# A change to a kernel

A Trainium2 kernel in Tile. Each change is traced through the code before it is run; then its result is given, and at the end why.

## The inputs

From the reference program:

~~~python
D_MODEL = 1024
BATCH = 1
SEQ = 256
DEPTH = 2
CTX_LEN = 256
GRID_W = 64
EPS = 1e-6
BR_WIDTH = D_MODEL // 2
N_BRANCH = 3
DA_SUB = 64
DA_VDIM = 2 * DA_SUB
DA_HEADS = BR_WIDTH // DA_VDIM
DA_QK = DA_HEADS * 2 * DA_SUB
BLOCK_Q = 128
ROPE_BASE = 10000.0
ROPE_NF = DA_SUB // 4
HY_WIDTH = BR_WIDTH
HY_SHORT = 3
HY_BANDS = 16
HY_EMB = 1 + 2 * HY_BANDS
HY_HIDDEN = 64
HY_TARGET = 1e-2
HY_FAST_DECAY = 0.3
HY_SLOW_DECAY = 1.5
HY_MIN_DECAY = math.log(HY_TARGET) / HY_SLOW_DECAY
HY_MAX_DECAY = math.log(HY_TARGET) / HY_FAST_DECAY
GM_WIDTH = BR_WIDTH
GM_GROUPS = 8
GM_CHUNK = 128
COL_K = 0
COL_V = COL_K + DA_QK
COL_Q = COL_V + BR_WIDTH
COL_GA = COL_Q + DA_QK
COL_HY = COL_GA + BR_WIDTH
COL_GB = COL_HY + 3 * HY_WIDTH
COL_GM = COL_GB + BR_WIDTH
COL_GC = COL_GM + 2 * GM_WIDTH
COL_MG = COL_GC + BR_WIDTH
COL_END = COL_MG + N_BRANCH * D_MODEL
DEPTH_2 = 1
HEAD_DIM = 64
ROPE_DIM = HEAD_DIM // 4
ROPE_THETA = 500000.0
NORM_EPS = 1e-6
ATTN_SCALE = HEAD_DIM ** -0.5
def setup_inputs(seed=0):
    out = dict(first_inputs(seed))
    for name, value in second_inputs(seed + 1).items():
        if name != "x":
            out[name + "_2"] = value
    return out
def setup_inputs(seed=0):
    import zlib
    import numpy as np
    out = dict(_drawn_inputs(seed))
    spreads = {}
    factors = {'ada_b': 2.77,
     'da_lambda': 6.628,
     'da_subln': 5.5,
     'hy_short_b': 3.892,
     'gm_ln_g': 8.0,
     'gm_ln_b': 8.0,
     'gm_bs': 3.044,
     'nsa_q_gain_2': 6.534,
     'nsa_kc_gain_2': 8.0,
     'nsa_ks_gain_2': 8.0,
     'nsa_kw_gain_2': 8.0,
     'nsa_pe_k_2': 8.0,
     'nsa_pe_v_2': 3.997,
     'moba_q_gain_2': 6.482,
     'moba_k_gain_2': 7.4,
     'g_ple_2': 3.849}
    for name, (base, spread) in spreads.items():
        noise = np.random.default_rng([zlib.crc32(name.encode()), seed]).standard_normal(out[name].shape)
        drawn = base * np.exp(spread * noise) if base else spread * noise
        out[name] = __import__('jax').numpy.asarray(drawn.astype(out[name].dtype))
    for name, factor in factors.items():
        out[name] = (out[name] * factor).astype(out[name].dtype)
    return out
~~~

## The kernel

This version passes the check below. Parts that the changes do not touch are left out, as marked.

~~~python
import math
from contextlib import ExitStack
import concourse.bass as bass
import concourse.tile as tile
from concourse import mybir
F32 = mybir.dt.float32
F32R = mybir.dt.float32r
I32 = mybir.dt.int32
AF = mybir.ActivationFunctionType
OP = mybir.AluOpType
AX = mybir.AxisListType
PSUM = bass.MemoryType.PSUM
EPS = 1e-6
NEG = -1.0e30
MAGIC = 12582912.0
INV2PI = 0.15915494309189535
C1 = 6.28125
C2 = 0.0019340515136718750
# ... lines 19 to 24 stand in the diff
        self.ctx, self.tc, self.nc, self.a, self.out = ctx, tc, tc.nc, a, out
        self._dbg = dbg
        self.n = 0
    def dbg(self, name, ap):
        if self._dbg is not None:
            self._dbg(name, ap)
    def nm(self, s):
        self.n += 1
        return f"{s}_{self.n}"
    def pool(self, name, bufs, psum=False, ctx=None):
        kw = dict(space=PSUM) if psum else {}
        return (ctx or self.ctx).enter_context(self.tc.tile_pool(name=name, bufs=bufs, **kw))
    def bank(self, w=512):
        return self.psm.tile([128, 512], F32, name=self.nm("pm"), tag="m")
    def gbank(self):
        return self.psg.tile([128, 512], F32, name=self.nm("pg"), tag="g")
    def tf(self, tag="tf"):
        return self.scr.tile([128, 512], F32, name=self.nm(tag), tag=tag, bufs=3 if tag == "tf" else 2)
    def col(self, n, tag="col"):
        return self.cols.tile([128, n], F32, name=self.nm(tag), tag=f"{tag}{n}")
    def mm(self, out, l, r, start=True, stop=True):
        self.nc.tensor.matmul(out, l, r, start=start, stop=stop)
# ... lines 47 to 49 left out
    def unit(self, ap, ku):
        nc = self.nc
        t = [p.tile([128, 1024], d, name=self.nm(n), tag=n)
             for p, d, n in ((self.wraw, F32, "raw"), (self.whi, F32R, "hi"), (self.wlo, F32R, "lo"))]
        n = ap.shape[-1]
        raw, hi, lo = [v[:, :n] for v in t]
        nc.sync.dma_start(raw, ap)
        nc.scalar.copy(hi, raw)
        nc.vector.tensor_tensor(lo, raw, hi.bitcast(F32), op=OP.subtract)
        return [v.rearrange("p (k c) -> p k c", k=ku) for v in (hi, lo)]
    def part_a(self, u, k0, f, op, T, o, first, last):
# ... lines 61 to 63 left out
        for k in range(ku):
            xh, xl = op(k0 + k)
            self.mm(o, hi[:, k, w], xh[:, :T], first and k == 0, False)
            self.mm(o, hi[:, k, w], xl[:, :T], False, False)
            self.mm(o, lo[:, k, w], xh[:, :T], False, last and k == ku - 1)
# ... lines 69 to 87 left out
    def part_b(self, u, k0, op, t, o, first, last, w=slice(0, 512)):
# ... lines 89 to 91 left out
        for k in range(ku):
            xh, xl = op(k0 + k)
            self.mm(o, xh[:, ts], hi[:, k, w], first and k == 0, False)
            self.mm(o, xh[:, ts], lo[:, k, w], False, False)
            self.mm(o, xl[:, ts], hi[:, k, w], False, last and k == ku - 1)
# ... lines 97 to 128 left out
    def hT_tile(self, xn, tcol, A, B, hTh, hTl):
        nc = self.nc
        for kh in range(2):
            ps = self.bank().rearrange("p (k t) -> p k t", k=4)
            for k in range(4):
                kk = kh * 4 + k
                nc.tensor.transpose(ps[:, k], xn[:, kk * 128:kk * 128 + 128], self.ident)
            tf = self.tf().rearrange("p (k t) -> p k t", k=4)
            if B is None:
                nc.vector.tensor_tensor(tf, ps, A[:, kh * 4:kh * 4 + 4].unsqueeze(2).to_broadcast([128, 4, 128]),
                                        op=OP.mult)
            else:
                for k in range(4):
                    kk = kh * 4 + k
                    nc.vector.tensor_scalar(tf[:, k], ps[:, k], A[:, kk:kk + 1], B[:, kk:kk + 1],
                                            op0=OP.mult, op1=OP.add)
            ks = slice(kh * 4, kh * 4 + 4)
            self.split(hTh[:, ks, tcol:tcol + 128], hTl[:, ks, tcol:tcol + 128], tf)
    def trans4(self, src, hi, lo):
        nc = self.nc
        ps = self.bank().rearrange("p (k t) -> p k t", k=4)
        for k in range(4):
            nc.tensor.transpose(ps[:, k], src[:, k * 128:k * 128 + 128], self.ident)
# ... lines 152 to 154 left out
            self.split(hi, lo, ps)
    def sin_red(self, out, a, n, shift=0.0, p=128):
        nc = self.nc
        k, r = self.tf()[:p, :n], self.tf()[:p, :n]
        if shift:
            nc.vector.tensor_scalar(r, a, shift, None, op0=OP.add)
            a = r
        nc.vector.tensor_scalar(k, a, INV2PI, MAGIC, op0=OP.mult, op1=OP.add)
        nc.vector.tensor_scalar(k, k, MAGIC, None, op0=OP.subtract)
        nc.vector.scalar_tensor_tensor(r, k, -C1, a, op0=OP.mult, op1=OP.add)
        nc.vector.scalar_tensor_tensor(r, k, -C2, r, op0=OP.mult, op1=OP.add)
        nc.vector.scalar_tensor_tensor(r, k, -C3, r, op0=OP.mult, op1=OP.add)
        nc.vector.tensor_scalar(r, r, PI_CLAMP, -PI_CLAMP, op0=OP.min, op1=OP.max)
        nc.scalar.activation(out, r, AF.Sin)
    def load_const(self, name, shape, dt=F32, pool=None, tag=None):
# ... lines 170 to 186 stand in the diff
        for q in range(4):
            self.mm(p2[:, q], rows[:, q * 128:q * 128 + 128], self.sel2)
        b = self.ada_b[:, l, ch * 4:ch * 4 + 4]
        nc.vector.tensor_tensor(self.mc[l][:, ch * 4:ch * 4 + 4, :], p2, b.unsqueeze(2).to_broadcast([128, 4, 2]),
                                op=OP.add)
    def mod_ab(self, l, kh):
        nc = self.nc
        ks = slice(kh * 4, kh * 4 + 4)
        for s in range(2):
            nc.vector.scalar_tensor_tensor(self.A[l][:, s, ks], self.mc[l][:, 8 + kh * 4:12 + kh * 4, s], 1.0,
                                           self.npre[:, l, ks], op0=OP.add, op1=OP.mult)
            nc.vector.tensor_copy(self.B[l][:, s, ks], self.mc[l][:, kh * 4:kh * 4 + 4, s])
    def gg_tile(self, l, s, g):
        nc = self.nc
        gc = self.col(8, "gcol")
        nc.vector.scalar_tensor_tensor(gc, self.mc[l][:, 16:24, s], 0.5, self.npost[:, l, :], op0=OP.mult, op1=OP.mult)
        for n in range(2):
            d = self.tf().rearrange("p (k t) -> p k t", k=4)
            nc.vector.tensor_tensor(d, self.ident.unsqueeze(1).to_broadcast([128, 4, 128]),
                                    gc[:, n * 4:n * 4 + 4].unsqueeze(2).to_broadcast([128, 4, 128]), op=OP.mult)
            ps = self.bank()
            self.mm(ps, self.ones, d.rearrange("p k t -> p (k t)"))
            nc.scalar.copy(g[:, n * 512:n * 512 + 512], ps)
    def filter_load(self, l):
        nc = self.nc
        f = self.filt
        s1, s2, s3, s4 = [self.slab(f"f{i}").rearrange("p a b -> p (a b)") for i in range(4)]
# ... lines 214 to 227 left out
        fc = f.tile([64, 4], F32, name=self.nm("ffc"), tag="ffc")
        nc.sync.dma_start(fc, self.a["hy_f_cols"][l])
        return w1, w2, w3, zT, hs, fc, eo, CS, dec, sqs
    def hyena_filter(self, l, ld):
# ... lines 232 to 235 left out
        for i, w in enumerate((w1, w2)):
            ps = self.bank()[:64, :256]
            self.mm(ps, w, src)
# ... lines 239 to 243 left out
        tcol = self.load_const("t0mask", [128, 2], pool=f)
        for t in range(2):
            h0 = self.bank()
            h1 = self.bank()
            self.mm(h0, src[:, t * 128:t * 128 + 128], w3[:, :512])
            self.mm(h1, src[:, t * 128:t * 128 + 128], w3[:, 512:])
# ... lines 250 to 257 left out
        for c in range(4):
            for t in range(2):
                self.mm(nps[:, 2 * c:2 * c + 2], sqs[:, t, c * 128:c * 128 + 128], self.ones[:, :2], t == 0, t == 1)
        ssq = self.col(4, "hss")
        nc.vector.tensor_copy(ssq, nps[:, :8].rearrange("p (c i) -> p c i", i=2)[:, :, 0])
        rr = f.tile([128, 4], F32, name=self.nm("rr"), tag="rr")
        self.rpow(rr, ssq)
        nc.vector.tensor_scalar(rr, rr, 1.0 / 256.0, None, op0=OP.mult)
        K = self.slab("hyK")
        for i in range(2):
            for fi in range(2):
                ps = self.bank()
                for t in range(2):
                    self.mm(ps, CS[:, t, i, fi * 128:fi * 128 + 128], eo[:, t, i], t == 0, t == 1)
                nc.scalar.copy(K[:, 2 * i + fi], ps)
        return K, rr
    def slab(self, name, dt=F32, T=None):
        return self.slabs.tile([128, 4, self.T], dt, name=self.nm(name), tag="slab")
    def short(self, ps, l, idx, o, nseg):
        nc = self.nc
        w = self.hsw[:, l]
        T = nseg * 256
        nc.scalar.activation(o, ps[:, :T], AF.Identity, bias=self.hsb[:, l, idx:idx + 1], scale=w[:, 1, idx:idx + 1])
        pv = ps[:, :T].rearrange("p (s t) -> p s t", s=nseg)
        ov = o.rearrange("p (s t) -> p s t", s=nseg)
        nc.vector.scalar_tensor_tensor(ov[:, :, 1:], pv[:, :, :255], w[:, 0, idx:idx + 1], ov[:, :, 1:],
                                       op0=OP.mult, op1=OP.add)
        nc.vector.scalar_tensor_tensor(ov[:, :, :255], pv[:, :, 1:], w[:, 2, idx:idx + 1], ov[:, :, :255],
                                       op0=OP.mult, op1=OP.add)
    def silu2(self, out, ps):
# ... lines 288 to 294 stand in the diff
        for name, idx in (("X1", 1), ("HV", 2), ("X0", 0)):
            bs = self.gemm_a(self.a["w_in"][l][W1CH[name]], op, T)
            s = self.slab("hy" + name)
            for b, f0, nf in bs:
                for i in range(nf):
                    f = f0 + i
                    self.short(b[:, i * T:i * T + T], l, idx * 4 + f, s[:, f, :T], nst)
# ... lines 302 to 310 stand in the diff
        nc = self.nc
        T = nst * 256
        C4 = self.C4
        PQ = []
        for s in range(nst):
            uT = self.slab("uT")
            for t in range(2):
                ps = self.bank().rearrange("p (k t) -> p k t", k=4)
                for f in range(4):
                    c0 = s * 256 + t * 128
                    nc.tensor.transpose(ps[:, f], u[:, f, c0:c0 + 128], self.ident)
                nc.scalar.copy(uT[:, t], ps.rearrange("p k t -> p (k t)"))
            pq = self.slab("pq")
            for fi in range(2):
                uc, uS = self.bank(), self.bank()
                for i, b in enumerate((uc, uS)):
                    for t in range(2):
                        self.mm(b, C4[:, t, i, fi * 128:fi * 128 + 128], uT[:, t], t == 0, t == 1)
# ... lines 329 to 339 left out
        for c in range(4):
            y = self.bank()
            for s in range(nst):
                for i in range(2):
                    for fi in range(2):
                        self.mm(y[:, s * 256:s * 256 + 256], PQ[s][:, 2 * i + fi, c * 128:c * 128 + 128],
                                C4[:, fi, i, :], i == 0 and fi == 0, i == 1 and fi == 1)
            t1 = self.tf()[:, :T]
            nc.scalar.activation(t1, y[:, :T], AF.Identity, bias=0.0, scale=rr[:, c:c + 1])
            nc.vector.scalar_tensor_tensor(t1, u[:, c, :T], self.hyb[:, l, c:c + 1], t1, op0=OP.mult, op1=OP.add)
            nc.vector.tensor_tensor(x0[:, c, :T], t1, x0[:, c, :T], op=OP.mult)
        return x0
    def rope1(self, out, ps, t):
# ... lines 353 to 355 left out
        cs = self.rope[:, t, 0].unsqueeze(1).to_broadcast([128, 8, 64])
        sn = self.rope[:, t, 1].rearrange("p (a h f) -> p a h f", a=2, h=2)
        tmp = self.tf()
        tv = tmp.rearrange("p (g a h f) -> p g a h f", g=8, a=2, h=2)
        nc.vector.tensor_tensor(out.rearrange("p (g d) -> p g d", g=8), ps.rearrange("p (g d) -> p g d", g=8), cs,
# ... lines 361 to 365 left out
    def qk_chunk(self, l, name, tiles, op, dst):
        nc = self.nc
        bs = self.gemm_b(self.a["w_in"][l][W1CH[name]], op, tiles)
        for t, b in zip(tiles, bs):
            r = self.tf()
            if t < 2:
                self.rope1(r, b, t)
# ... lines 373 to 375 left out
    def lam(self, l):
# ... lines 377 to 383 left out
        nc.vector.tensor_reduce(s, pr, axis=AX.X, op=OP.add)
        e = self.col(2, "lame")
        nc.scalar.activation(e, s, AF.Exp)
        li = 0.8 - 0.6 * math.exp(-0.3 * l)
        nl = self.c1.tile([128, 1], F32, name=self.nm("nlam"), tag=f"nlam{l}")
        nc.vector.tensor_tensor(nl, e[:, 1:2], e[:, 0:1], op=OP.subtract)
        nc.vector.tensor_scalar(nl, nl, li, None, op0=OP.subtract)
        sub = self.c1.tile([128, 1], F32, name=self.nm("sub"), tag=f"sub{l}")
# ... lines 392 to 394 left out
    def diff_tile(self, qt, kT, v, keys, qT, nl, yT):
# ... lines 396 to 401 left out
        for h in range(4):
# ... lines 403 to 405 left out
            p = self.att.tile([128, 2, 512], F32, name=self.nm("p"), tag="p")
            for m in range(2):
                r = slice(64 * m, 64 * m + 64)
                self.mm(sb[m][:, :KN], qT[r, h, qt * 128:qt * 128 + 128], kT[r, h, k0:k0 + KN])
                nc.vector.tensor_reduce(mx[:, m:m + 1], sb[m][:, :KN], axis=AX.X, op=OP.max)
# ... lines 411 to 423 left out
            for k in range(nk):
                nc.tensor.transpose(tp[:, k], w[:, k * 128:k * 128 + 128], self.ident)
            wT = self.att.tile([128, 4, 128], F32, name=self.nm("wT"), tag="wT")
            nc.scalar.copy(wT[:, :nk], tp[:, :nk])
            o = sb[1][:, :128]
            for k in range(nk):
                self.mm(o, wT[:, k], v[:, k0 // 128 + k, h * 128:h * 128 + 128], k == 0, k == nk - 1)
            jk = self.att.tile([128, 128], F32, name=self.nm("aj"), tag="aj")
# ... lines 432 to 440 left out
    def gmlp(self, l, tiles, op):
# ... lines 442 to 444 left out
        gsl = self.slab("gconst")
# ... lines 446 to 448 left out
            nc.sync.dma_start(lng[:, i], bass.AP(tensor=ap.tensor, offset=ap.offset + l * 512, ap=[[0, 128], [1, 512]]))
        wsT = gsl[:, 2:4].rearrange("p a (g q) -> p (a g) q", g=4)
        nc.sync.dma_start(wsT, self.a["gm_wsT"][l])
        v = self.slab("gv")
        bs = self.gemm_b(win[W1CH["GV"]], op, tiles)
        for t, b in zip(tiles, bs):
            sm = self.col(1, "gsm")
            vv = v[:, t]
            nc.scalar.activation(vv, b, AF.Gelu, accum_out=sm)
            mu = self.col(1, "gmu")
            nc.vector.tensor_scalar(mu, sm, -1.0 / 512.0, None, op0=OP.mult)
            nc.vector.tensor_scalar(vv, vv, mu, None, op0=OP.add)
            sv = self.col(1, "gsv")
            jk = self.tf()
            nc.scalar.activation(jk, vv, AF.Square, accum_out=sv)
# ... lines 464 to 473 stand in the diff
            self.mm(ps, wsT[:, g, :], v[:, :n, gs])
            nc.vector.scalar_tensor_tensor(u[:, :n, gs], ps, self.gbs[:, l, g:g + 1], u[:, :n, gs],
                                           op0=OP.add, op1=OP.mult)
        yT = self.slab("ycT")
        for t in tiles:
            self.trans4(u[:, t], yT[:, :, t * 128:t * 128 + 128], None)
        return yT
    def gate(self, ap, op, T, yT, sc):
        nc = self.nc
        gh, gl = self.slab("gh", F32R), self.slab("gl", F32R)
        for b, f0, nf in self.gemm_a(ap, op, T):
            fs = slice(f0, f0 + nf)
            g = self.tf("w")
            self.silu2(g, b)
# ... lines 488 to 491 left out
    def sel_chunk(self, ap, op, T):
        sel = self.slab("sel")
# ... lines 494 to 496 left out
    def up_chunk(self, ap, gop, T, sel, acc, outhl):
# ... lines 498 to 500 left out
        if first:
            acc = self.slab("acc")
# ... lines 503 to 506 left out
                                           op0=OP.add, op1=OP.mult)
            if first:
                continue
            nc.vector.tensor_tensor(acc[:, fs, :T], acc[:, fs, :T], t1, op=OP.add)
            if outhl is not None:
                self.split(outhl[0][:, fs, :T], outhl[1][:, fs, :T], acc[:, fs, :T])
        return acc
    def block1(self, x1):
        nc, a = self.nc, self.a
        self.mc = [self.c1.tile([128, 24, 2], F32, name=f"mc{l}") for l in range(2)]
        self.A = [self.c1.tile([128, 2, 8], F32, name=f"modA{l}") for l in range(2)]
        self.B = [self.c1.tile([128, 2, 8], F32, name=f"modB{l}") for l in range(2)]
        xin = [a["x"], a["ctx"]]
        xs = []
        for s in range(2):
# ... lines 522 to 529 stand in the diff
        nc.scalar.activation(th, c1, AF.Tanh, scale=0.5)
        nc.vector.tensor_scalar(th, th, 0.5, 0.5, op0=OP.mult, op1=OP.add)
        nc.vector.tensor_tensor(self.cs[:, :, 0:2], c1, th, op=OP.mult)
        for s in range(2):
            for t in range(2):
                r = self.row_rstd(xs[s][:, t])
                nc.vector.tensor_scalar(xs[s][:, t], xs[s][:, t], r, None, op0=OP.mult)
# ... lines 537 to 542 stand in the diff
            self.mod_ab(0, kh)
            for k in range(kh * 4, kh * 4 + 4):
                ps = self.gbank() if kh == 0 else self.bank()
                for s in range(2):
                    for t in range(2):
                        c0 = s * 256 + t * 128
                        nc.tensor.transpose(ps[:, c0:c0 + 128], xs[s][:, t, k * 128:k * 128 + 128], self.ident)
                tf = self.tf()
                for s in range(2):
                    sl = slice(s * 256, s * 256 + 256)
                    if s == 0:
                        nc.vector.tensor_scalar(tf[:, sl], ps[:, sl], self.A[0][:, s, k:k + 1],
                                                self.B[0][:, s, k:k + 1], op0=OP.mult, op1=OP.add)
                    else:
                        nc.scalar.activation(tf[:, sl], ps[:, sl], AF.Identity, bias=self.B[0][:, s, k:k + 1],
                                             scale=self.A[0][:, s, k:k + 1])
                self.split(hTh[:, k], hTl[:, k], tf)
        filt = self.hyena_filter(0, fl)
        def wide(s):
            return s.rearrange("p a b -> p (a b)").rearrange("p (t d) -> p t d", t=2)
        for l in range(2):
            nst = 2 if l == 0 else 1
            tiles = [0, 1, 2, 3][:2 * nst]
            T = 256 * nst
            def op(k, hTh=hTh, hTl=hTl):
                return hTh[:, k], hTl[:, k]
# ... lines 569 to 577 stand in the diff
            nl, sub = self.lam(l)
# ... lines 579 to 588 stand in the diff
            accs = [None, None]
            outs = []
            for bi, (gn, yT, sc) in ((1, ("GB", yb, 0.5)), (2, ("GC", yc, 0.5)), (0, ("GA", ya, sub))):
                gop = self.gate(win[W1CH[gn]], op, T, yT, sc)
                for n in range(2):
                    sel = self.sel_chunk(win[W1CH["MG"] + bi * 2 + n], op, T)
                    hl = None
                    if bi == 0:
# ... lines 597 to 605 stand in the diff
            ggs = self.slab("gg").rearrange("p a b -> p (a b)").rearrange("p (s n) -> p s n", s=2)
            for s in range(nst):
                self.gg_tile(l, s, ggs[:, s])
            raw0 = self.slab("raw0")
            ss = self.col(8, "oss")
            bs = self.gemm_b(a["w_out"][l, 0], oop, tiles)
            for t, b in zip(tiles, bs):
                nc.scalar.copy(raw0[:, t], b)
                jk = self.tf()
                nc.scalar.activation(jk, b, AF.Square, scale=1.0 / 64.0, accum_out=ss[:, 2 * t:2 * t + 1])
            bs = self.gemm_b(a["w_out"][l, 1], oop, tiles, "t")
            if l == 0:
                hTh = self.hT.tile([128, 8, 512], F32R, name="hTh1", tag="hTh")
                hTl = self.hT.tile([128, 8, 512], F32R, name="hTl1", tag="hTl")
                xr = [wide(self.slab("xr")) for _ in range(2)]
                for s in range(2):
                    nc.sync.dma_start(xr[s], xin[s].rearrange("(t p) d -> p t d", p=128))
                xw = wide(self.slab("xw"))
# ... lines 624 to 647 left out
    def rope_tables(self):
        nc = self.nc
        pos = self.load_const("pos", [128, 3], I32, pool=self.c2)
        invf = self.load_const("invf", [128, 8], pool=self.c2)
# ... lines 652 to 660 left out
        for dst, shift in ((self.c16, math.pi / 2), (self.s16, 0.0)):
# ... lines 662 to 665 left out
    def norm_rope(self, dst, src, gain, tc, H, P=128):
# ... lines 667 to 671 left out
        nc.vector.tensor_reduce(ss, sq.rearrange("p (h d) -> p h d", h=H), axis=AX.X, op=OP.add)
# ... lines 673 to 688 left out
        tm = self.scr.tile([128, 2, 8, 16], F32, name=self.nm("rt"), tag="rt")[:P, :, :H]
# ... lines 690 to 696 left out
    def soft_unit(self, t, mms, vs):
# ... lines 698 to 700 left out
        for dst, l, r in mms:
            self.mm(s[:, dst, :KN], l, r)
# ... lines 703 to 705 left out
        nc.vector.tensor_reduce(mx, s[:, :, :KN], axis=AX.X, op=OP.max)
        nb = self.col(2, "nb")
        nc.vector.tensor_scalar(nb, mx, -0.125, None, op0=OP.mult)
        p = self.att.tile([128, 2, 256], F32, name=self.nm("p"), tag="p")
# ... lines 710 to 713 left out
        for m in range(2):
            for k in range(t + 1):
                nc.tensor.transpose(tp[:, m, k], p[:, m, k * 128:k * 128 + 128], self.ident)
        wT = self.att.tile([128, 2, 2, 128], F32, name=self.nm("wT"), tag="wT")
# ... lines 718 to 721 left out
        for m in range(2):
            for k in range(t + 1):
                self.mm(o[:, m], wT[:, m, k], vs(m, k), k == 0, k == t)
        return o, rs
    def compress(self, ck, vbig):
        nc, a = self.nc, self.a
        X = self.slab("cX").rearrange("p a b -> p (a b)").rearrange("p (v g t) -> p v g t", v=2, g=2)
# ... lines 729 to 731 left out
        pe = self.load_const("pe", [128, 2, 16], pool=self.c2)
        FP = self.slab("cF").rearrange("p a b -> p (a b)").rearrange("p (v j r) -> p v j r", v=2, j=16)
# ... lines 734 to 739 left out
        sel32 = self.load_const("sel32", [128, 32], pool=self.c2)
        gm = self.load_const("gmask", [32, 2], pool=self.c2)
        vm = self.load_const("vmask", [128, 8], pool=self.c2)
        w2 = self.load_const("c_w2", [128, 2, 2, 64], pool=self.c2)
        res = []
        for v in range(2):
            hp = self.bank()[:, :256]
            for jq in range(4):
                w1 = self.slab("cw1")
                nc.sync.dma_start(w1, a["c_w1"][v, jq // 2][:, (jq % 2) * 4:(jq % 2) * 4 + 4])
                for jj in range(4):
                    j = jq * 4 + jj
                    q = 32 * (j % 4)
                    self.mm(hp[q:q + 32], FP[:, v, j, :], w1[:, jj, :], j < 4, j >= 12)
# ... lines 754 to 756 left out
            for i in range(2):
                self.mm(hT[:, i * 32:i * 32 + 32], rows[:, i * 128:i * 128 + 128], sel32)
            ha = self.scr.tile([128, 64], F32, name=self.nm("ha"), tag="ha", bufs=1)
            self.silu2(ha, hT)
            h4 = self.scr.tile([128, 2, 4, 32], F32, name=self.nm("h4"), tag="h4", bufs=1)
# ... lines 762 to 764 left out
            for i in range(2):
                self.mm(o, h4[:, i].rearrange("p b r -> p (b r)"), w2[:, v, i], i == 0, i == 1)
            res.append(o)
            if v == 0:
# ... lines 769 to 774 left out
                nc.tensor.transpose(tp, kb.rearrange("p g d -> p (g d)"), self.ident[:32, :32])
# ... lines 776 to 781 left out
    def cmp_tile(self, t, qT, gate, oc):
        nc = self.nc
        ps = self.bank()[:, :128]
        for i in range(4):
            self.mm(ps[:, i * 32:i * 32 + 32], qT[:, i, t * 128:t * 128 + 128], self.kcT)
        sh = [128, 8, 16]
        p = self.scr.tile([128, 8, 16], F32, name=self.nm("cp"), tag="cp", bufs=1)
# ... lines 789 to 791 left out
        nc.vector.tensor_reduce(mx, p, axis=AX.X, op=OP.max)
# ... lines 793 to 796 left out
        nc.vector.tensor_reduce(s, p, axis=AX.X, op=OP.add)
# ... lines 798 to 802 left out
        nc.tensor.transpose(tp, p.rearrange("p h c -> p (h c)"), self.ident)
        pT = self.scr.tile([128, 128], F32, name=self.nm("cpT"), tag="cpT", bufs=1)
        nc.scalar.copy(pT, tp)
        self.mm(oc, pT, self.vbig.rearrange("p h d -> p (h d)"))
        return cf
    def block2(self, x):
# ... lines 809 to 814 left out
        self.causal = self.load_const("causal", [128, 128], pool=self.c2)
        self.cmask = self.load_const("cmpmask", [128, 2, 2, 16], pool=self.c2)
        g2 = self.load_const("g_cols", [128, 3, 8], pool=self.c2)
        def new_hT(i):
            hh = self.hT.tile([128, 8, 256], F32R, name=self.nm("h2h"), tag="hTh")
            hl = self.hT.tile([128, 8, 256], F32R, name=self.nm("h2l"), tag="hTl")
            def tile_(t):
                r = self.row_rstd(x[:, t])
                xw = self.slab("xw2").rearrange("p a b -> p (a b)")
# ... lines 824 to 831 left out
        qT = self.slab("q2T")
# ... lines 833 to 840 left out
        for t in range(2):
# ... lines 842 to 846 left out
            for s in range(2):
                nc.tensor.transpose(tp[:, s], kn[:, s * 128:s * 128 + 128], self.ident)
# ... lines 849 to 867 left out
        ynh, ynl = self.slab("ynh", F32R), self.slab("ynl", F32R)
# ... lines 869 to 892 left out
        for nmx, gi in (("MQ", 4), ("MK", 5)):
            bs = self.gemm_b(w[W2CH[nmx]], op, [0, 1])
            d = self.slab("mT")
# ... lines 896 to 901 left out
        vm = self.slab("vm").rearrange("p (t a) b -> p t (a b)", t=2)
        for t in range(2):
            nc.scalar.copy(vm[:, t], bs[t])
        ymh, yml = self.slab("ymh", F32R), self.slab("yml", F32R)
# ... lines 906 to 921 left out
        for bi, (gh, gl) in enumerate(((ynh, ynl), (ymh, yml))):
            for n in range(2):
                hl = None
                if bi:
                    hl = (self.slab("o2h", F32R), self.slab("o2l", F32R))
# ... lines 927 to 942 left out
        phl = self.slab("pT", F32R)
# ... lines 944 to 946 left out
        ple = [self.slab("ple").rearrange("p a b -> p (a b)") for _ in range(2)]
# ... lines 948 to 956 left out
        for j in range(NJ):
# ... lines 958 to 961 left out
            ah = self.att.tile([128, 2, 256], F32R, name=self.nm("ah"), tag="p")
            al = self.att.tile([128, 2, 256], F32R, name=self.nm("al"), tag="wT")
# ... lines 964 to 984 left out
                nc.vector.scalar_tensor_tensor(o, th, 1.0, ple[t][:, ns], op0=OP.add, op1=OP.mult)
                nc.vector.tensor_tensor(o, o, x[:, t, ns], op=OP.add)
                nc.sync.dma_start(self.out.rearrange("(t p) d -> t p d", p=128)[t][:, ns], o)
    def phase_pools(self, es, tag, T, hT, raw, hi, lo, slabs, g, m):
        def P(n, bufs, psum=False):
            return self.pool(tag + n, bufs, psum, es)
        self.scr = P("scr", 2)
        self.att = P("att", 2)
        self.cols = P("cols", 3)
        self.hT = P("hT", hT)
        self.wraw, self.whi, self.wlo = P("wraw", raw), P("whi", hi), P("wlo", lo)
        self.slabs = P("slabs", slabs)
        self.T = T
        self.psg, self.psm = P("psg", g, True), P("psm", m, True)
# ... lines 999 to 1005 stand in the diff
        nc.vector.memset(self.mhalf, -0.5)
        x1 = self.const.tile([128, 2, 1024], F32, name="x1")
        with ExitStack() as es:
# ... lines 1009 to 1024 stand in the diff
            self.phase_pools(es, "b", 256, 1, 4, 7, 7, 15, 4, 4)
            self.block2(x1)
def prepare(inp):
    import numpy as np
    f32 = np.float32
    def c(v):
        return np.ascontiguousarray(v)
    def chunks(w, cols=512):
        K, N = w.shape[-2:]
        v = w.reshape(w.shape[:-2] + (K // 256, 2, 128, N // cols, cols))
        n = v.ndim
        lead = tuple(range(n - 5))
        v = v.transpose(lead + (n - 2, n - 5, n - 3, n - 4, n - 1))
        return c(v.reshape(v.shape[:-2] + (2 * cols,)))
    def chunks_a(w):
        K, N = w.shape[-2:]
        v = w.reshape(w.shape[:-2] + (K // 512, 4, 128, N // 512, 2, 256))
        n = v.ndim
        lead = tuple(range(n - 6))
        v = v.transpose(lead + (n - 3, n - 2, n - 6, n - 4, n - 5, n - 1))
        return c(v.reshape(lead and v.shape[:len(lead)] + (N // 512, K // 256, 128, 1024) or (N // 512, K // 256, 128, 1024)))
    def mixed(w, is_a):
        b, a_ = chunks(w), chunks_a(w)
        return c(np.where(np.array(is_a)[:, None, None, None], a_, b))
    def cols(v, n):
        return v.reshape(v.shape[:-1] + (n, 128))
    g = {k: np.asarray(v) for k, v in inp.items()}
# ... lines 1052 to 1069 stand in the diff
    o["hy_f_cols"] = c(np.stack([g["hy_f_b1"], g["hy_f_b2"], g["hy_f_freq"][:, 0], g["hy_f_freq"][:, 1]], axis=-1))
# ... lines 1071 to 1077 stand in the diff
    qp = np.array([(i + 4 * q) * 64 + d for i in range(4) for q in range(2) for d in range(64)])
    gp = np.array([1280 + (i + 4 * q) * 3 + j for j in range(3) for i in range(4) for q in range(2)])
    r = np.arange
    order = np.concatenate([qp, r(768, 1280), r(1304, 4888)])
    o["w_in_2"] = mixed(wi[:, order], [ch >= 5 for ch in range(9)])
    o["w_in_2c"] = chunks(wi[:, np.concatenate([r(512, 768), gp])], 280)[0]
    o["w_up_2"] = c(np.stack([chunks_a(g["w_up_nsa_2"][0][qp]), chunks_a(g["w_up_moba_2"][0])]))
    o["w_out_2"] = chunks(g["w_out_2"][0])
    fi = g["w_ffn_in_2"][0]
    fo = np.concatenate([np.concatenate([r(j * 256, j * 256 + 256), 2816 + r(j * 256, j * 256 + 256)]) for j in range(11)])
    o["w_ffn_in_2"] = chunks_a(fi[:, fo])
    o["w_ffn_out_2"] = c(g["w_ffn_out_2"][0].reshape(11, 2, 128, 1024))
    o["w_ple_gate_2"] = chunks(g["w_ple_gate_2"][0])
    o["w_ple_proj_2"] = c(g["w_ple_proj_2"][0].reshape(2, 128, 1024))
    o["pT"] = c(g["p_2"][0, 0].T.reshape(2, 128, 256).transpose(1, 0, 2))
    for n in ("nsa_q_gain_2", "nsa_kc_gain_2", "nsa_ks_gain_2", "nsa_kw_gain_2", "moba_q_gain_2", "moba_k_gain_2"):
        o[n] = c(g[n])
    o["g_cols"] = c(np.stack([g["g_mix_2"][0], g["g_ffn_2"][0], g["g_ple_2"][0]]).reshape(3, 8, 128).transpose(2, 0, 1))
    pos = g["positions_2"][0]
    pos = pos.astype(np.int32) if pos.dtype != np.int32 else pos
    pc = np.concatenate([pos[31::16][:15], pos[:1]])
    o["pos"] = c(np.stack([pos[:128], pos[128:], np.tile(pc, 8)], axis=1))
    def pe2(v):
        return v.reshape(2, 16, 64).transpose(0, 2, 1).reshape(128, 16)
    o["pe"] = c(np.stack([pe2(g["nsa_pe_k_2"][0]), pe2(g["nsa_pe_v_2"][0])], axis=1))
    def cw1(v):
        return v.reshape(2, 16, 64, 256).transpose(1, 0, 2, 3).reshape(2, 8, 128, 256).transpose(0, 2, 1, 3)
# ... lines 1105 to 1112 stand in the diff
    o["vmask"] = c(((rr[:, None] // 32 == np.arange(8)[None] // 2) & ((rr[:, None] % 32) // 16 == np.arange(8)[None] % 2))
                   .astype(f32))
    o["causal"] = np.where(rr[None] <= rr[:, None], 0.0, NEG).astype(f32)
    cend = np.arange(16) * 16 + 31
    cend[15] = 1 << 20
    ok = cend[None] <= np.arange(256)[:, None]
    cm = np.stack([np.where(ok, 0.0, NEG), ok.astype(np.float64)], axis=1).astype(f32)
    o["cmpmask"] = c(cm.reshape(2, 128, 2, 16).transpose(1, 0, 2, 3))
    o["invf"] = c(np.broadcast_to((f32(500000.0) ** (-np.arange(8, dtype=f32) / f32(8))).astype(f32), (128, 8)))
    tt = np.arange(256)
    th = 2 * np.pi * (tt[None] + 0.5) / 512.0
    def dft(shift):
# ... lines 1125 to 1131 stand in the diff
    colp = np.tile(np.arange(64, dtype=f32), 4)
# ... lines 1133 to 1139 stand in the diff
    z = np.concatenate([t, np.cos(bands * wpos), -np.sin(bands * wpos)], axis=-1).astype(f32)
    o["zT"] = c(z.T)
    deltas = np.abs(np.linspace(math.log(1e-2) / 1.5, math.log(1e-2) / 0.3, 512, dtype=f32))
    o["decay"] = c(np.exp(-t * deltas).astype(f32).reshape(2, 128, 512).transpose(1, 0, 2))
# ... lines 1144 to 1149 stand in the diff
    import concourse.bacc as bacc
    from concourse.bass_utils import run_bass_kernel_spmd
    arrays = prepare(inputs)
    nc = bacc.Bacc("TRN2", target_bir_lowering=False, num_devices=1)
    aps = {n: nc.dram_tensor(n, v.shape, mybir.dt.from_np(v.dtype), kind="ExternalInput").ap() for n, v in arrays.items()}
    out = nc.dram_tensor("out_0_dram", (256, 1024), F32, kind="ExternalOutput").ap()
    with tile.TileContext(nc) as tc, ExitStack() as ctx:
        Body(ctx, tc, aps, out).run()
    r = run_bass_kernel_spmd(nc, [arrays], core_ids=[0])
    return np.asarray(r.results[0]["out_0_dram"]).reshape(1, 256, 1024)
~~~

## The check

Each version is built for the chip and then run in the instruction-level simulator with its race detector on. The run must end, and the outputs must be finite and agree with the reference within bounds. A version can fail by a data race, a semaphore race, a deadlock, NaN or inf, wrong values, a read of memory that it has not written, or a refusal by the build. The simulator fills memory that was never written with NaN and refuses most reads of bytes that still belong to an earlier tile. Tile gives a tile its slot at its first write; tiles of one tag take their slots in the order in which the code first writes them, while other ready work may be reordered; a deadlock over slots is found when the kernel is built. The race detector takes semaphore waits and drains, with what follows from them, as order. Queue order serves between TensorE's matmuls and transposes, except in the row-tile case below; on another engine it does not order a compute instruction's write after an earlier compute instruction's read, whatever the distance. It also counts as data races, when nothing orders them, two engines on one PSUM bank and 32-partition quadrant, reads included; two matmuls from different row tiles of one tiling mode into one bank and quadrant; and two Pool instructions in which different Q7 cores both read or both write the same 16 partitions, the cores being counted from each operand's start partition. A wait on an engine's compute instruction covers its earlier compute instructions. Most reads of SBUF or PSUM bytes last written under another tensor's name are refused, padding included.

## Change 1, to the kernel above

~~~diff
--- before.py
+++ after.py
@@ -19,6 +19,8 @@
 C3 = 1.2556659146019e-06
 PI_CLAMP = 3.1415925
 W1CH = dict(K=0, V=1, Q=2, GA=3, X0=4, X1=5, HV=6, GB=7, GU=8, GV=9, GC=10, MG=11)
+PACK_A = dict(ident=(128,), cin=(8, 2), sel2=(2,), ada_b=(2, 24), npre=(2, 8), npost=(2, 8))
+PACK_B = dict(C4=(2, 2, 256), rope=(2, 2, 64), hsw=(2, 3, 12), hsb=(2, 12), hyb=(2, 4), gbs=(2, 8))
 W2CH = dict(Q=0, KV=1, MQ=2, MK=3, MV=4, GA=5, GB=7)
 class Body:
     def __init__(self, ctx, tc, a, out, dbg=None):
@@ -170,17 +172,28 @@
         t = (pool or self.const).tile(shape, dt, name=self.nm(name), tag=tag or name)
         self.nc.sync.dma_start(t, self.a[name])
         return t
+    def load_pack(self, name, spec, pool):
+        n = sum(math.prod(v) for v in spec.values())
+        t = pool.tile([128, n], F32, name=self.nm(name), tag=name)
+        self.nc.sync.dma_start(t, self.a[name])
+        o = 0
+        for k, v in spec.items():
+            w = math.prod(v)
+            p = t[:, o:o + w]
+            if len(v) == 2:
+                p = p.rearrange("p (a b) -> p a b", a=v[0])
+            elif len(v) == 3:
+                p = p.rearrange("p (a b c) -> p a b c", a=v[0], b=v[1])
+            setattr(self, k, p)
+            o += w
     def mod_chunk(self, l, ch):
         nc = self.nc
         ps = self.bank()
-        for u in range(4):
-            raw = self.wraw.tile([128, 1024], F32, name=self.nm("raw"), tag="raw")
+        for u in range(2):
+            raw = self.slab("ada")
             nc.sync.dma_start(raw, self.a["ada_w"][l, ch, u])
-            raw = raw.rearrange("p (k c) -> p k c", k=2)
-            for j in range(2):
-                k = 2 * u + j
-                q = 32 * (k % 4)
-                self.mm(ps[q:q + 32, :], self.cs[:, k, :], raw[:, j, :], start=(k < 4), stop=(k >= 4))
+            for j in range(4):
+                self.mm(ps[32 * j:32 * j + 32, :], self.cs[:, 4 * u + j, :], raw[:, j, :], start=(u == 0), stop=(u == 1))
         rows = self.tf("th")
         nc.vector.tensor_copy(rows, ps)
         p2 = self.bank()[:, :8].rearrange("p (k s) -> p k s", k=4)
@@ -288,7 +301,10 @@
         t = self.tf("th")[:, :ps.shape[-1]]
         self.nc.scalar.activation(t, ps, AF.Tanh, scale=0.5)
         self.nc.vector.scalar_tensor_tensor(out, t, 1.0, ps, op0=OP.add, op1=OP.mult)
-    def hyena_in(self, l, nst, op, bg):
+    def step(self):
+        if self.bg:
+            self.bg.pop(0)()
+    def hyena_in(self, l, nst, op):
         nc = self.nc
         T = nst * 256
         res = {}
@@ -302,9 +318,7 @@
                 if name == "HV":
                     fs = slice(f0, f0 + nf)
                     nc.vector.tensor_tensor(s[:, fs, :T], s[:, fs, :T], res["X1"][:, fs, :T], op=OP.mult)
-            for b in bg[:3]:
-                b()
-            del bg[:3]
+            self.step()
             res[name] = s
         return res["HV"], res["X0"]
     def hyena_core(self, l, nst, u, x0, K, rr):
@@ -464,10 +478,12 @@
             r = self.rstd_from(sv, 1.0 / 512.0)
             nc.vector.scalar_tensor_tensor(vv, vv, r, lng[:, 0], op0=OP.mult, op1=OP.mult)
             nc.vector.tensor_tensor(vv, vv, lng[:, 1], op=OP.add)
+        self.step()
         u = self.slab("gu")
         bs = self.gemm_b(win[W1CH["GU"]], op, tiles)
         for t, b in zip(tiles, bs):
             nc.scalar.activation(u[:, t], b, AF.Gelu)
+        self.step()
         for g in range(8):
             ps = self.bank()[:, :n * 64].rearrange("p (t d) -> p t d", t=n)
             gs = slice(g * 64, g * 64 + 64)
@@ -522,8 +538,9 @@
             t = self.slab("xs").rearrange("p a b -> p (a b)").rearrange("p (t d) -> p t d", t=2)
             nc.sync.dma_start(t, xin[s].rearrange("(t p) d -> p t d", p=128))
             xs.append(t)
-        c1 = self.c1.tile([128, 8, 2], F32, name="cin")
-        nc.sync.dma_start(c1, a["cc"])
+            if s == 0:
+                self.load_pack("packA", PACK_A, self.const)
+        c1 = self.cin
         self.cs = self.c1.tile([128, 8, 32], F32, name="cs")
         nc.vector.memset(self.cs, 0.0)
         th = self.col(16, "cth").rearrange("p (k s) -> p k s", k=8)
@@ -537,6 +554,7 @@
         hTh = self.hT.tile([128, 8, 512], F32R, name="hTh0", tag="hTh")
         hTl = self.hT.tile([128, 8, 512], F32R, name="hTl0", tag="hTl")
         fl = self.filter_load(0)
+        self.load_pack("packB", PACK_B, self.c1)
         for kh in range(2):
             self.mod_chunk(0, kh)
             self.mod_chunk(0, 2 + kh)
@@ -569,9 +587,9 @@
             win = a["w_in"][l]
             if l == 0:
                 K, rr = filt
-                bg = [lambda p=p: self.mod_chunk(*p) for p in
+                self.bg = [lambda p=p: self.mod_chunk(*p) for p in
                       ((0, 4), (0, 5), (1, 0), (1, 2), (1, 1), (1, 3), (1, 4), (1, 5))]
-            u, x0 = self.hyena_in(l, nst, op, bg if l == 0 else [])
+            u, x0 = self.hyena_in(l, nst, op)
             if l == 1:
                 K, rr = self.hyena_filter(l, self.filter_load(l))
             yb = self.hyena_core(l, nst, u, x0, K, rr)
@@ -579,10 +597,16 @@
             yc = self.gmlp(l, tiles, op)
             kT, v = self.slab("kT"), self.slab("v")
             self.qk_chunk(l, "K", [0, 1, 2, 3], op, kT)
+            self.step()
             for t, b in enumerate(self.gemm_b(win[W1CH["V"]], op, [0, 1, 2, 3])):
                 nc.scalar.copy(v[:, t], b)
+            self.step()
             qT = self.slab("qT")
             self.qk_chunk(l, "Q", tiles, op, qT)
+            self.step()
+            if l == 0:
+                for kh in range(2):
+                    self.mod_ab(1, kh)
             ya = self.slab("yaT")
             for t in tiles:
                 self.diff_tile(t, kT, v, (0, 512) if t < 2 else (256, 256), qT, nl, ya)
@@ -597,9 +621,6 @@
                         hl = (self.slab("oh", F32R), self.slab("ol", F32R))
                         outs.append(hl)
                     accs[n] = self.up_chunk(a["w_branch"][l, bi, n], gop, T, sel, accs[n], hl)
-            if l == 0:
-                for kh in range(2):
-                    self.mod_ab(1, kh)
             def oop(k, outs=outs):
                 h = outs[k // 4]
                 return h[0][:, k % 4], h[1][:, k % 4]
@@ -999,7 +1020,6 @@
     def run(self):
         nc, a = self.nc, self.a
         self.const = self.pool("const", 1)
-        self.ident = self.load_const("ident", [128, 128])
         self.ones = self.const.tile([128, 128], F32, name="ones")
         nc.vector.memset(self.ones, 1.0)
         self.mhalf = self.const.tile([128, 1], F32, name="mhalf")
@@ -1009,16 +1029,6 @@
             self.c1 = self.pool("c1", 1, ctx=es)
             self.filt = self.pool("filt", 1, ctx=es)
             self.phase_pools(es, "a", 512, 1, 3, 4, 4, 10, 4, 4)
-            self.sel2 = self.load_const("sel2", [128, 2], pool=self.c1)
-            self.ada_b = self.load_const("ada_b", [128, 2, 24], pool=self.c1)
-            self.npre = self.load_const("npre", [128, 2, 8], pool=self.c1)
-            self.npost = self.load_const("npost", [128, 2, 8], pool=self.c1)
-            self.hsw = self.load_const("hsw", [128, 2, 3, 12], pool=self.c1)
-            self.hsb = self.load_const("hsb", [128, 2, 12], pool=self.c1)
-            self.hyb = self.load_const("hyb", [128, 2, 4], pool=self.c1)
-            self.gbs = self.load_const("gbs", [128, 2, 8], pool=self.c1)
-            self.C4 = self.load_const("dft_u", [128, 2, 2, 256], pool=self.c1)
-            self.rope = self.load_const("rope1", [128, 2, 2, 64], pool=self.c1)
             self.block1(x1)
         with ExitStack() as es:
             self.c2 = self.pool("c2", 1, ctx=es)
@@ -1052,18 +1062,18 @@
     o = {}
     o["x"] = c(g["x"][0])
     o["ctx"] = c(g["ctx"][0])
-    o["cc"] = c(np.stack([g["c"][0], g["c_ctx"]]).reshape(2, 8, 128).transpose(2, 1, 0))
-    o["ada_w"] = chunks(g["ada_w"])
-    o["ada_b"] = c(cols(g["ada_b"], 24).transpose(2, 0, 1))
-    o["npre"] = c(cols(g["norm_pre"], 8).transpose(2, 0, 1))
-    o["npost"] = c(cols(g["norm_post"], 8).transpose(2, 0, 1))
+    cin = c(np.stack([g["c"][0], g["c_ctx"]]).reshape(2, 8, 128).transpose(2, 1, 0))
+    o["ada_w"] = c(g["ada_w"].reshape(2, 2, 4, 128, 6, 512).transpose(0, 4, 1, 3, 2, 5))
+    ada_b = c(cols(g["ada_b"], 24).transpose(2, 0, 1))
+    npre = c(cols(g["norm_pre"], 8).transpose(2, 0, 1))
+    npost = c(cols(g["norm_post"], 8).transpose(2, 0, 1))
     ia = [ch not in (0, 1, 2, 8, 9) for ch in range(17)]
     o["w_in"] = c(np.stack([chunks(g["w_in"][0]), mixed(g["w_in"][1], ia)]))
     o["da_lambda"] = c(g["da_lambda"])
     o["da_subln"] = c(g["da_subln"])
-    o["hsw"] = c(cols(g["hy_short_w"], 12).transpose(3, 0, 1, 2))
-    o["hsb"] = c(cols(g["hy_short_b"], 12).transpose(2, 0, 1))
-    o["hyb"] = c(cols(g["hy_bias"], 4).transpose(2, 0, 1))
+    hsw = c(cols(g["hy_short_w"], 12).transpose(3, 0, 1, 2))
+    hsb = c(cols(g["hy_short_b"], 12).transpose(2, 0, 1))
+    hyb = c(cols(g["hy_bias"], 4).transpose(2, 0, 1))
     o["hy_f_w1"] = c(g["hy_f_w1"])
     o["hy_f_w2"] = c(g["hy_f_w2"])
     o["hy_f_w3"] = c(g["hy_f_w3"])
@@ -1071,7 +1081,7 @@
     o["gm_ln_g"] = c(g["gm_ln_g"])
     o["gm_ln_b"] = c(g["gm_ln_b"])
     o["gm_wsT"] = c(g["gm_ws"].transpose(0, 3, 1, 2))
-    o["gbs"] = c(g["gm_bs"].transpose(2, 0, 1))
+    gbs = c(g["gm_bs"].transpose(2, 0, 1))
     o["w_branch"] = c(np.stack([chunks(g["w_branch"][0]), chunks_a(g["w_branch"][1])]))
     o["w_out"] = chunks(g["w_out"])
     wi = g["w_in_2"][0]
@@ -1105,8 +1115,8 @@
     o["c_w1"] = c(np.stack([cw1(g["nsa_ck_w1_2"][0]), cw1(g["nsa_cv_w1_2"][0])]))
     o["c_w2"] = c(np.stack([g["nsa_ck_w2_2"][0].reshape(2, 128, 64), g["nsa_cv_w2_2"][0].reshape(2, 128, 64)])
                   .transpose(2, 0, 1, 3))
-    o["ident"] = np.eye(128, dtype=f32)
-    o["sel2"] = c((np.arange(128)[:, None] % 32 == np.arange(2)[None]).astype(f32))
+    ident = np.eye(128, dtype=f32)
+    sel2 = c((np.arange(128)[:, None] % 32 == np.arange(2)[None]).astype(f32))
     o["sel32"] = c((np.arange(128)[:, None] % 32 == np.arange(32)[None]).astype(f32))
     rr = np.arange(128)
     o["gmask"] = c(((rr[:32, None] // 16) == np.arange(2)[None]).astype(f32))
@@ -1125,7 +1135,7 @@
         ang = (tt[:, None] + shift) * th
         v = np.stack([np.cos(ang), np.sin(ang)], axis=1).astype(f32)
         return c(v.reshape(2, 128, 2, 256).transpose(1, 0, 2, 3))
-    o["dft_u"] = dft(0.5)
+    C4 = dft(0.5)
     o["dft_k"] = dft(0.0)
     inv = (f32(10000.0) ** (-np.arange(16, dtype=f32) / f32(16))).astype(f32)
     row = np.repeat(np.arange(4, dtype=f32), 64)
@@ -1133,7 +1143,7 @@
     ang = np.stack([row[:, None] * inv, colp[:, None] * inv], axis=1)
     cs, sn = np.cos(ang), np.sin(ang)
     tab = np.stack([np.stack([cs, cs], axis=2).reshape(256, 64), np.stack([-sn, sn], axis=2).reshape(256, 64)], axis=1)
-    o["rope1"] = c(tab.astype(f32).reshape(2, 128, 2, 64).transpose(1, 0, 2, 3))
+    rope = c(tab.astype(f32).reshape(2, 128, 2, 64).transpose(1, 0, 2, 3))
     t = np.linspace(0.0, 1.0, 256, dtype=f32)[:, None]
     wpos = (f32(2.0 * math.pi / 256) * np.arange(256, dtype=f32))[:, None]
     bands = np.linspace(1e-4, 15, 16, dtype=f32)[None]
@@ -1144,6 +1154,10 @@
     m = np.ones((128, 2), f32)
     m[0, 0] = 0.0
     o["t0mask"] = m
+    loc = locals()
+    for n, spec in (("packA", PACK_A), ("packB", PACK_B)):
+        o[n] = c(np.concatenate([loc[k].reshape(128, -1) for k in spec], axis=1))
+        assert o[n].dtype == f32 and all(loc[k].size == 128 * math.prod(v) for k, v in spec.items())
     return o
 def kernel(**inputs):
     import numpy as np
~~~

### Trace

1. The diff, hunk by hunk.
- New `PACK_A` and `PACK_B` give names and free shapes.
- `load_pack` writes one `[128, n]` tile and sets views as attributes. `mod_chunk` streams two `slab("ada")` tiles (tag `slab`) instead of four `raw` tiles.
- `step()` pops one entry of `self.bg`; `hyena_in` loses `bg` and calls `step` once per name.
- `gmlp` calls `step` twice.
- `block1`: packA goes into `const` between the two `xs` loads, `c1 = self.cin`, packB goes into pool `c1` after `filter_load(0)`, there are three more steps, and `mod_ab(1, kh)` moves ahead of `diff_tile`.
- `run` loses the separate constant loads.
- `prepare` turns these arrays into locals, relays `ada_w`, and concatenates the packs.

2. Do pack offsets and shapes match the host arrays? packA widths are ident 128, cin 16, sel2 2, ada_b 48, npre 16, npost 16, in all 226. Host `cin` is (2,8,128) transposed by (2,1,0), giving (128,8,2), and the spec says (8,2). `ada_b` is (128,2,24); `npre` and `npost` are (128,2,8); `sel2` is (128,2). packB: `dft(0.5)` returns (128,2,2,256), 1024 wide; `rope` is (128,2,2,64), 256; `hsw` (128,2,3,12), 72; `hsb` 24; `hyb` 8; `gbs` (128,2,8), 16. The total is 1400. Each `reshape(128, -1)` is row-major, and `rearrange("p (a b c) -> p a b c", a=.., b=..)` undoes it. Both sides walk the spec in the same order, so the offsets agree.

3. Does `locals()` find the right objects? `loc = locals()` is taken in the function body before the comprehensions, so `loc[k]` works inside them. None of `ident, cin, sel2, C4, rope, hsw, hsb, hyb, gbs` is bound again in the printed lines after its assignment. On dtype, `ident`, `sel2`, `C4` and `rope` are cast to f32. The rest were loaded before into F32 tiles by `nc.sync.dma_start`, and the Trainium skill's DMA page allows a cast during DMA only from GpSimd, so they are f32 and the assert holds.

4. Attribute clashes: the `setattr` names include `rope`, `C4` and `cin`. The methods are `rope1`, `rope_tables`, `norm_rope`; pools are `c1`, `cols`, `const`. Nothing is overwritten.

5. Who writes `self.ident` before its first read? The old load stood at the start of `run`; now the write comes at s == 0 of the `xs` loop. The lines of `run` before `block1` are memsets, the `x1` tile and pools, with no transpose. The first printed reader is the transpose in the kh loop, later than the load. Block 2 reads `self.ident[:32, :32]`; packA is in `const`, which stays open, and slicing an AP is legal. `sel2` serves `mod_chunk` only, while block 2 has its own `sel32`.

6. packB readers: `short` reads `hsw` and `hsb`, `hyena_core` reads `C4` and `hyb`, `rope1` reads `rope`, `gmlp` reads `gbs`. All run after the kh loop. Would `filter_load(0)`, which precedes packB, need `C4`? It returns its own `CS`; its middle lines are left out, but they stay unchanged. Block 2 reads none of these in printed lines, so closing `c1` is harmless.

7. The `ada_w` layout. The host reshapes to (l=2, u=2, j=4, p=128, ch=6, col=512) and transposes by (0,4,1,3,2,5), giving [l, ch, u, p, j, col]. The slice `[l, ch, u]` is [128,4,512], and the slab in phase a is `[128, 4, self.T]` with T = 512. Row = 512u + 128j + p, so k = 4u + j pairs with `self.cs[:, 4 * u + j, :]`. First trip u=0, j=0: k=0, partitions 0..31, start. Middle u=0, j=3: k=3, partitions 96..127, start. Last u=1, j=3: k=7, partitions 96..127, stop. The old q = 32*(k%4) is the same as 32j.

8. Accumulation bits: four groups are open in one bank. Does a start clear another's sum? The Trainium skill's PSUM page puts the zero region at bank × quadrants written, and says groups in different quadrants are independent. Each M = 32 output fills exactly one quadrant. The operands all start at partition 0 with K = 128, so there is a single row tile. All 128 × 512 values of `ps` are written before `tensor_copy(rows, ps)`, and Tile places that wait.

9. Is every background chunk issued before use? The list has 8 entries. Layer 0 calls are 3 in `hyena_in`, 2 in `gmlp`, and one each after K, V and Q: 8. Pops: (0,4), (0,5), (1,0) in `hyena_in`; (1,2), (1,1) in `gmlp`; (1,3), (1,4), (1,5) after K, V, Q. `mod_ab(1, kh)` reads columns 0..15 of `mc[1]`, chunks 0..3, the last popped after K. It now stands after Q, behind all of them. `gg_tile(0)` reads columns 16..23, chunks 4 and 5, done early. In layer 1 `self.bg` is an empty list and `step` does nothing. `self.bg` exists before the first `hyena_in`. The count fits exactly.

10. Slot deadlock on tag `slab` with 10 slots: does any point need more? kh loop: xs 2, f0..f3 at most 4, ada 2, total at most 8; two more `ada` tiles make at most 10. The following `ada` waits for matmuls of the first, which need only `cs`, the DMA and an `m` bank. Would slots have to rotate strictly? `yb` already lives across gconst, gv, gu, ycT, kT, v, qT, yaT, gh, gl and sel, more than ten tiles, so slots come from a free pool.

11. Other steps. In `hyena_in`: K, X1, HV, X0 plus 2 ada, 6, with perhaps leftover f slabs whose readers precede. `gmlp`: yb, gconst, gv, gu plus 2, 6. After Q: yb, yc, kT, v, qT plus 2, 7. An `ada` tile takes its slot only after every earlier slab has, and its release depends on earlier code alone, so early DMA cannot starve an earlier tile.

12. PSUM tag `m`: the preceding gemm's banks are `gbank()` tiles of tag `g`, so `mod_chunk` with its two `bank()` tiles takes none of them; each `step` also sits after the loop that drains them. In `hyena_in` it follows the `for b, f0, nf in bs` loop. Tag `th` has 2 buffers, each consumed at once.

13. Space: phase a holds the same data, and `ada` adds no slot. Phase b gains only packA's 904 bytes against ident's 512, about 0.4 KiB; the growth is small and block 2's full total cannot be formed from the printed lines.

14. Operands: `self.ident` is now a strided view, row pitch 226 elements, unit step inside, partitions from dim 0. It serves transposes and the `unsqueeze(1).to_broadcast` multiply. Scalars such as `self.hsb[:, l, idx:idx + 1]` stay [128,1] F32 at 4-byte alignment. Legal.

15. Weighing: no fault was followed to a failure. The riskiest new access is the `ada` slab sharing ten slots with long-lived tiles; the need of at most 8 in step 10 closes it. The exact count of eight steps before `mod_ab(1, kh)` closes the value risk. A residual doubt is phase b space. The forecast is that the version passes.

Verdict before the run: it passes the check (chance of passing: 90 in 100).

### Result

The version passed the check.

## Why change 1 passed

A near version read memory that it had not written, or went out of bounds:

~~~text
RuntimeError: Attempt to read data for sbuf tensor mc1_100 (id: 10) accessed memory that's uninitialized
~~~

From that version to this one:

~~~diff
--- before.py
+++ after.py
@@ -302,8 +302,8 @@
         self.nc.scalar.activation(t, ps, AF.Tanh, scale=0.5)
         self.nc.vector.scalar_tensor_tensor(out, t, 1.0, ps, op0=OP.add, op1=OP.mult)
-    def step(self, bg):
-        if bg:
-            bg.pop(0)()
-    def hyena_in(self, l, nst, op, bg):
+    def step(self):
+        if self.bg:
+            self.bg.pop(0)()
+    def hyena_in(self, l, nst, op):
         nc = self.nc
         T = nst * 256
@@ -319,5 +319,5 @@
                     fs = slice(f0, f0 + nf)
                     nc.vector.tensor_tensor(s[:, fs, :T], s[:, fs, :T], res["X1"][:, fs, :T], op=OP.mult)
-            self.step(bg)
+            self.step()
             res[name] = s
         return res["HV"], res["X0"]
@@ -479,8 +479,10 @@
             nc.vector.scalar_tensor_tensor(vv, vv, r, lng[:, 0], op0=OP.mult, op1=OP.mult)
             nc.vector.tensor_tensor(vv, vv, lng[:, 1], op=OP.add)
+        self.step()
         u = self.slab("gu")
         bs = self.gemm_b(win[W1CH["GU"]], op, tiles)
         for t, b in zip(tiles, bs):
             nc.scalar.activation(u[:, t], b, AF.Gelu)
+        self.step()
         for g in range(8):
             ps = self.bank()[:, :n * 64].rearrange("p (t d) -> p t d", t=n)
@@ -586,7 +588,7 @@
             if l == 0:
                 K, rr = filt
-                bg = [lambda p=p: self.mod_chunk(*p) for p in
+                self.bg = [lambda p=p: self.mod_chunk(*p) for p in
                       ((0, 4), (0, 5), (1, 0), (1, 2), (1, 1), (1, 3), (1, 4), (1, 5))]
-            u, x0 = self.hyena_in(l, nst, op, bg if l == 0 else [])
+            u, x0 = self.hyena_in(l, nst, op)
             if l == 1:
                 K, rr = self.hyena_filter(l, self.filter_load(l))
@@ -596,8 +598,14 @@
             kT, v = self.slab("kT"), self.slab("v")
             self.qk_chunk(l, "K", [0, 1, 2, 3], op, kT)
+            self.step()
             for t, b in enumerate(self.gemm_b(win[W1CH["V"]], op, [0, 1, 2, 3])):
                 nc.scalar.copy(v[:, t], b)
+            self.step()
             qT = self.slab("qT")
             self.qk_chunk(l, "Q", tiles, op, qT)
+            self.step()
+            if l == 0:
+                for kh in range(2):
+                    self.mod_ab(1, kh)
             ya = self.slab("yaT")
             for t in tiles:
@@ -614,7 +622,4 @@
                         outs.append(hl)
                     accs[n] = self.up_chunk(a["w_branch"][l, bi, n], gop, T, sel, accs[n], hl)
-            if l == 0:
-                for kh in range(2):
-                    self.mod_ab(1, kh)
             def oop(k, outs=outs):
                 h = outs[k // 4]
~~~

The place most easily broken is the drain of the background list. Three `step()` calls in `hyena_in` issue only (0,4), (0,5) and (1,0). Of the other five `mod_chunk` calls, (1,2), (1,1) and (1,3) need their pops before `self.mod_ab(1, kh)` reads `self.mc[1]`, and (1,4) and (1,5) need theirs before `gg_tile` of layer 1 reads columns 16 to 23.

The near version passed `bg` only to `hyena_in` and popped one entry per name, so three of eight ran. Chunks 1 to 5 of `mc1` were never written. `mod_ab(1, 0)` reads `self.mc[l][:, 8 + kh * 4:12 + kh * 4, s]`, which is chunk 2. The message names `mc1_100` as uninitialized; that this read is the one refused is likely, since the message names no instruction.

The passing version holds the list in `self.bg` and adds `self.step()` twice in `gmlp` and once each after K, V and Q. That makes 3 + 2 + 3 = 8 pops for 8 entries. `mod_ab(1, kh)` now follows the last pop, and it needs chunks 0 to 3, complete after K. The kernel before the change ran `bg[:3]` three times, 3 + 3 + 2, which also emptied the list.

The deciding rule, that most reads of unwritten memory are refused, comes from the message and the stated check. The pop count comes from the code.

On a chip. No chip run of this version is shown, and a pass in the simulator leaves that open.

The trace in hindsight. The forecast was right. Step 9 decided it: 8 entries, 8 calls in layer 0, and `mod_ab(1, kh)` behind all of them; the near run confirms that this is the real risk. One detail of step 10 is false: `yb` does not live across `sel`, since its reader is `gate`, which comes before `sel_chunk`, and the other tiles listed there are ten. With the `uT` and `pq` slabs of `hyena_core` there are still more than ten, so the inference stands. The recount gives packA 226, packB 1400, 904 against 512 bytes, and k = 4u + j. The result settles the doubt about phase b space and, at the build, the slot question of steps 10 and 11. Step 6 rested on left-out lines of `filter_load`, and step 10 inferred the free pool from tiles that outlive more than ten successors.

To carry over. When deferred work is popped from a list at fixed call sites, count the pops against the entries, and check that every entry writing a part of a buffer is popped before the first read of that part.
